# Recurrent-gate matmuls cut to their non-zero rows and paired across PE row groups, with a new PSUM bank layout for the gate outputs

A Trainium2 kernel in raw Bass, reviewed for correctness before it was run.

## The reference

~~~python
import jax, jax.numpy as jnp
from jax import lax
import numpy as np
D_MODEL = 1024
BATCH = 1
SEQ = 256
DEPTH = 2
N_A_LAYERS = DEPTH // 2
N_B_LAYERS = DEPTH - N_A_LAYERS
LRU_WIDTH = D_MODEL * 3 // 2
LRU_BLOCKS = 16
LRU_BLOCK_W = LRU_WIDTH // LRU_BLOCKS
CONV_WIDTH = 4
LRU_C = 8.0
N_Q_HEADS = 16
N_KV_HEADS = 2
GROUP = N_Q_HEADS // N_KV_HEADS
HEAD_DIM = 64
ATT_WIDTH = N_Q_HEADS * HEAD_DIM
WINDOW = 128
BLOCK = 128
EPS = 1e-6
def rmsnorm(x, g):
    x32 = x.astype(jnp.float32)
    y = x32 * lax.rsqrt(jnp.mean(x32 * x32, axis=-1, keepdims=True) + EPS)
    return (y * g.astype(jnp.float32)).astype(x.dtype)
def causal_depthwise_conv(u, w, b):
    r = u.shape[-1]
    out = lax.conv_general_dilated(
        u, w.astype(u.dtype)[:, None, :], window_strides=(1,),
        padding=[(CONV_WIDTH - 1, 0)],
        dimension_numbers=("NWC", "WIO", "NWC"),
        feature_group_count=r)
    return out + b.astype(u.dtype)
def _linear_combine(c1, c2):
    a1, b1 = c1
    a2, b2 = c2
    return a1 * a2, a2 * b1 + b2
def rglru_layer(x, norm_g, w_in, conv_w, conv_b, wr, br, wi, bi, lam, w_out):
    bsz, seq, _ = x.shape
    h = rmsnorm(x, norm_g)
    u = h @ w_in
    xb, gate = u[..., :LRU_WIDTH], u[..., LRU_WIDTH:]
    xb = causal_depthwise_conv(xb, conv_w, conv_b)
    xs = xb.reshape(bsz, seq, LRU_BLOCKS, LRU_BLOCK_W)
    r = jax.nn.sigmoid((jnp.einsum('bshi,hij->bshj', xs, wr).reshape(bsz, seq, LRU_WIDTH) + br).astype(jnp.float32))
    i = jax.nn.sigmoid((jnp.einsum('bshi,hij->bshj', xs, wi).reshape(bsz, seq, LRU_WIDTH) + bi).astype(jnp.float32))
    log_a = -LRU_C * r * jax.nn.softplus(-lam.astype(jnp.float32))
    a = jnp.exp(log_a)
    b = jnp.sqrt(-jnp.expm1(2.0 * log_a)) * (i * xb.astype(jnp.float32))
    _, hs = lax.associative_scan(_linear_combine, (a, b), axis=1)
    y = hs.astype(x.dtype) * jax.nn.silu(gate)
    return x + y @ w_out
def sliding_window_sink_attention(q, k, v, sinks):
    bsz, seq = q.shape[0], q.shape[1]
    nb = seq // BLOCK
    qb = q.reshape(bsz, nb, BLOCK, N_KV_HEADS, GROUP, HEAD_DIM)
    def band(t):
        cur = t.reshape(bsz, nb, BLOCK, N_KV_HEADS, HEAD_DIM)
        prev = jnp.concatenate([jnp.zeros_like(cur[:, :1]), cur[:, :-1]], axis=1)
        return jnp.concatenate([prev, cur], axis=2)
    kb, vb = band(k), band(v)
    scale = HEAD_DIM ** -0.5
    s = jnp.einsum('bnqkgd,bnskd->bnkgqs', qb, kb).astype(jnp.float32) * scale
    qi = jnp.arange(BLOCK)[:, None] + BLOCK
    kj = jnp.arange(2 * BLOCK)[None, :]
    dist = qi - kj
    abs_k = jnp.arange(nb)[:, None, None] * BLOCK - BLOCK + kj[None]
    valid = (dist >= 0)[None] & (dist < WINDOW)[None] & (abs_k >= 0)
    slopes = jnp.exp2(-8.0 * jnp.arange(1, N_Q_HEADS + 1, dtype=jnp.float32) / N_Q_HEADS)
    slopes = slopes.reshape(N_KV_HEADS, GROUP)
    alibi = -slopes[:, :, None, None] * dist.astype(jnp.float32)[None, None]
    s = jnp.where(valid[None, :, None, None], s + alibi[None, None], -jnp.inf)
    sink = sinks.astype(jnp.float32).reshape(N_KV_HEADS, GROUP)[None, None, :, :, None, None]
    m = jnp.maximum(jnp.max(s, axis=-1, keepdims=True), sink)
    p = jnp.exp(s - m)
    denom = jnp.sum(p, axis=-1, keepdims=True) + jnp.exp(sink - m)
    p = (p / denom).astype(v.dtype)
    o = jnp.einsum('bnkgqs,bnskd->bnqkgd', p, vb)
    return o.reshape(bsz, seq, ATT_WIDTH)
def swa_layer(x, k, v, norm_g, w_in, q_norm_g, sinks, w_out):
    bsz, seq, _ = x.shape
    h = rmsnorm(x, norm_g)
    u = h @ w_in
    q, gate = u[..., :ATT_WIDTH], u[..., ATT_WIDTH:]
    q = rmsnorm(q.reshape(bsz, seq, N_Q_HEADS, HEAD_DIM), q_norm_g)
    o = sliding_window_sink_attention(q, k, v, sinks)
    y = o * jax.nn.silu(gate)
    return x + y @ w_out
def first_inputs(seed: int = 0) -> dict:
    key = jax.random.key(seed)
    ks = jax.random.split(key, 20)
    nA, nB, R, D = N_A_LAYERS, N_B_LAYERS, LRU_WIDTH, D_MODEL
    f32 = jnp.float32
    nrm = lambda k, shape, s: jax.random.normal(k, shape, f32) * s
    x = jax.random.normal(ks[0], (BATCH, SEQ, D), f32)
    a_norm_g = 1.0 + nrm(ks[1], (nA, D), 0.02)
    a_w_in = nrm(ks[2], (nA, D, 2 * R), D ** -0.5)
    a_conv_w = nrm(ks[3], (nA, CONV_WIDTH, R), CONV_WIDTH ** -0.5)
    a_conv_b = nrm(ks[4], (nA, R), 0.01)
    a_gate_r_w = nrm(ks[5], (nA, LRU_BLOCKS, LRU_BLOCK_W, LRU_BLOCK_W), LRU_BLOCK_W ** -0.5)
    a_gate_r_b = nrm(ks[6], (nA, R), 0.01)
    a_gate_i_w = nrm(ks[7], (nA, LRU_BLOCKS, LRU_BLOCK_W, LRU_BLOCK_W), LRU_BLOCK_W ** -0.5)
    a_gate_i_b = nrm(ks[8], (nA, R), 0.01)
    a8 = jax.random.uniform(ks[9], (nA, R), f32, 0.9, 0.999)
    a0 = a8 ** (1.0 / LRU_C)
    a_lambda = jnp.log(a0) - jnp.log1p(-a0)
    a_w_out = nrm(ks[10], (nA, R, D), R ** -0.5)
    kv_norm_g = 1.0 + nrm(ks[11], (D,), 0.02)
    w_kv = nrm(ks[12], (D, 2 * N_KV_HEADS * HEAD_DIM), D ** -0.5)
    k_norm_g = 1.0 + nrm(ks[13], (HEAD_DIM,), 0.02)
    b_norm_g = 1.0 + nrm(ks[14], (nB, D), 0.02)
    b_w_in = nrm(ks[15], (nB, D, 2 * ATT_WIDTH), D ** -0.5)
    q_norm_g = 1.0 + nrm(ks[16], (nB, HEAD_DIM), 0.02)
    sinks = nrm(ks[17], (nB, N_Q_HEADS), 0.5)
    b_w_out = nrm(ks[18], (nB, ATT_WIDTH, D), ATT_WIDTH ** -0.5)
    return {"x": x, "a_norm_g": a_norm_g, "a_w_in": a_w_in, "a_conv_w": a_conv_w,
            "a_conv_b": a_conv_b, "a_gate_r_w": a_gate_r_w, "a_gate_r_b": a_gate_r_b,
            "a_gate_i_w": a_gate_i_w, "a_gate_i_b": a_gate_i_b, "a_lambda": a_lambda,
            "a_w_out": a_w_out, "kv_norm_g": kv_norm_g, "w_kv": w_kv, "k_norm_g": k_norm_g,
            "b_norm_g": b_norm_g, "b_w_in": b_w_in, "q_norm_g": q_norm_g, "sinks": sinks,
            "b_w_out": b_w_out}
def first_block(x, a_norm_g, a_w_in, a_conv_w, a_conv_b, a_gate_r_w, a_gate_r_b,
              a_gate_i_w, a_gate_i_b, a_lambda, a_w_out, kv_norm_g, w_kv, k_norm_g,
              b_norm_g, b_w_in, q_norm_g, sinks, b_w_out):
    bsz, seq, _ = x.shape
    k = v = None
    for layer in range(DEPTH):
        if layer < N_A_LAYERS:
            l = layer
            x = rglru_layer(x, a_norm_g[l], a_w_in[l], a_conv_w[l], a_conv_b[l],
                            a_gate_r_w[l], a_gate_r_b[l], a_gate_i_w[l], a_gate_i_b[l],
                            a_lambda[l], a_w_out[l])
            if layer == N_A_LAYERS - 1:
                kv = rmsnorm(x, kv_norm_g) @ w_kv
                kv = kv.reshape(bsz, seq, 2, N_KV_HEADS, HEAD_DIM)
                k = rmsnorm(kv[:, :, 0], k_norm_g)
                v = kv[:, :, 1]
        else:
            l = layer - N_A_LAYERS
            x = swa_layer(x, k, v, b_norm_g[l], b_w_in[l], q_norm_g[l], sinks[l], b_w_out[l])
    return x
DEPTH_2 = 1
N_HEADS_MOBA = 8
N_HEADS_SB = 8
D_MOBA = N_HEADS_MOBA * HEAD_DIM
D_SB = N_HEADS_SB * HEAD_DIM
MOBA_BLOCK = 256
MOBA_TOP_K = 3
Q_CHUNK = 128
ROPE_THETA = 500000.0
ROPE_DIM = HEAD_DIM // 4
D_FF = 2816
FFN_RES = 0.5
D_IN = 3 * D_MOBA + 3 * D_SB + 2 * D_MODEL
NEG = -1e30
def rms_norm(x, g):
    x32 = x.astype(jnp.float32)
    y = x32 * lax.rsqrt(jnp.mean(x32 * x32, axis=-1, keepdims=True) + EPS)
    return y.astype(x.dtype) * g
def swiglu(x, w_gate, w_up, w_down):
    return (jax.nn.silu(x @ w_gate) * (x @ w_up)) @ w_down
def partial_rotary(x, positions):
    half = ROPE_DIM // 2
    inv_freq = ROPE_THETA ** (-jnp.arange(half, dtype=jnp.float32) * 2.0 / ROPE_DIM)
    ang = positions.astype(jnp.float32)[:, None, :, None] * inv_freq
    cos = jnp.cos(ang).astype(x.dtype)
    sin = jnp.sin(ang).astype(x.dtype)
    x1, x2, rest = x[..., :half], x[..., half:ROPE_DIM], x[..., ROPE_DIM:]
    return jnp.concatenate([x1 * cos - x2 * sin, x2 * cos + x1 * sin, rest], axis=-1)
def split_heads(x, n):
    b, t, _ = x.shape
    return x.reshape(b, t, n, HEAD_DIM).transpose(0, 2, 1, 3)
def merge_heads(x):
    b, h, t, d = x.shape
    return x.transpose(0, 2, 1, 3).reshape(b, t, h * d)
def moba_attention(q, k, v):
    B, H, T, hd = q.shape
    nb = -(-T // MOBA_BLOCK)
    pad = nb * MOBA_BLOCK - T
    k_pad = jnp.pad(k, ((0, 0), (0, 0), (0, pad), (0, 0)))
    v_pad = jnp.pad(v, ((0, 0), (0, 0), (0, pad), (0, 0)))
    kb = k_pad.reshape(B, H, nb, MOBA_BLOCK, hd)
    vb = v_pad.reshape(B, H, nb, MOBA_BLOCK, hd)
    k_mean = jnp.mean(kb.astype(jnp.float32), axis=3)
    k_sel = min(MOBA_TOP_K, nb)
    scale = hd ** -0.5
    bi = jnp.arange(B)[:, None, None, None]
    hi = jnp.arange(H)[None, :, None, None]
    offs = jnp.arange(MOBA_BLOCK)
    blk_ids = jnp.arange(nb)
    def chunk(c):
        start = c * Q_CHUNK
        qc = lax.dynamic_slice_in_dim(q, start, Q_CHUNK, axis=2)
        t = start + jnp.arange(Q_CHUNK)
        own = start // MOBA_BLOCK
        gate = jnp.einsum('bhqd,bhnd->bhqn', qc.astype(jnp.float32), k_mean)
        gate = jnp.where(blk_ids < own, gate, NEG)
        _, idx = lax.top_k(gate, k_sel)
        valid = idx < own
        ks = kb[bi, hi, idx]
        vs = vb[bi, hi, idx]
        s_sel = jnp.einsum('bhqd,bhqkld->bhqkl', qc, ks).astype(jnp.float32) * scale
        s_sel = jnp.where(valid[..., None], s_sel, NEG).reshape(B, H, Q_CHUNK, k_sel * MOBA_BLOCK)
        k_own = lax.dynamic_index_in_dim(kb, own, axis=2, keepdims=False)
        v_own = lax.dynamic_index_in_dim(vb, own, axis=2, keepdims=False)
        s_own = jnp.einsum('bhqd,bhld->bhql', qc, k_own).astype(jnp.float32) * scale
        pos_own = own * MOBA_BLOCK + offs
        s_own = jnp.where(pos_own[None, :] <= t[:, None], s_own, NEG)
        p = jax.nn.softmax(jnp.concatenate([s_sel, s_own], axis=-1), axis=-1).astype(v.dtype)
        p_sel = p[..., :k_sel * MOBA_BLOCK].reshape(B, H, Q_CHUNK, k_sel, MOBA_BLOCK)
        p_own = p[..., k_sel * MOBA_BLOCK:]
        return (jnp.einsum('bhqkl,bhqkld->bhqd', p_sel, vs)
                + jnp.einsum('bhql,bhld->bhqd', p_own, v_own))
    out = lax.map(chunk, jnp.arange(T // Q_CHUNK))
    return out.transpose(1, 2, 0, 3, 4).reshape(B, H, T, hd)
def stick_breaking_attention(q, k, v):
    B, H, T, hd = q.shape
    scale = hd ** -0.5
    s_pos = jnp.arange(T)
    def chunk(c):
        start = c * Q_CHUNK
        qc = lax.dynamic_slice_in_dim(q, start, Q_CHUNK, axis=2)
        t = start + jnp.arange(Q_CHUNK)
        z = jnp.einsum('bhqd,bhsd->bhqs', qc, k).astype(jnp.float32) * scale
        past = s_pos[None, :] < t[:, None]
        log_fail = jnp.where(past, jax.nn.log_sigmoid(-z), 0.0)
        later = lax.cumsum(log_fail, axis=3, reverse=True) - log_fail
        w = jnp.where(past, jnp.exp(jax.nn.log_sigmoid(z) + later), 0.0)
        return jnp.einsum('bhqs,bhsd->bhqd', w.astype(v.dtype), v)
    out = lax.map(chunk, jnp.arange(T // Q_CHUNK))
    return out.transpose(1, 2, 0, 3, 4).reshape(B, H, T, hd)
def hybrid_mixer(u, positions, w_in, b_gate, w_branch_moba, w_branch_sb, w_out):
    proj = u @ w_in
    cuts = [D_MOBA, 2 * D_MOBA, 3 * D_MOBA, 3 * D_MOBA + D_SB, 3 * D_MOBA + 2 * D_SB,
            3 * D_MOBA + 3 * D_SB, 3 * D_MOBA + 3 * D_SB + D_MODEL]
    q_a, k_a, v_a, q_b, k_b, v_b, g_a, g_b = jnp.split(proj, cuts, axis=-1)
    q_a = partial_rotary(split_heads(q_a, N_HEADS_MOBA), positions)
    k_a = partial_rotary(split_heads(k_a, N_HEADS_MOBA), positions)
    y_a = merge_heads(moba_attention(q_a, k_a, split_heads(v_a, N_HEADS_MOBA)))
    y_b = merge_heads(stick_breaking_attention(split_heads(q_b, N_HEADS_SB),
                                               split_heads(k_b, N_HEADS_SB),
                                               split_heads(v_b, N_HEADS_SB)))
    gates = jax.nn.sigmoid(jnp.concatenate([g_a, g_b], axis=-1) + b_gate)
    gate_a, gate_b = gates[..., :D_MODEL], gates[..., D_MODEL:]
    merged = gate_a * (y_a @ w_branch_moba) + gate_b * (y_b @ w_branch_sb)
    return merged @ w_out
def second_inputs(seed: int = 0) -> dict:
    key = jax.random.key(seed)
    ks = jax.random.split(key, 18)
    def w(k, shape, fan_in):
        return jax.random.normal(k, shape, jnp.float32) * fan_in ** -0.5
    def gain(k):
        return 1.0 + 0.05 * jax.random.normal(k, (DEPTH_2, D_MODEL), jnp.float32)
    return {
        "x": jax.random.normal(ks[0], (BATCH, SEQ, D_MODEL), jnp.float32),
        "positions": jnp.broadcast_to(jnp.arange(SEQ, dtype=jnp.int32), (BATCH, SEQ)),
        "ffn1_norm": gain(ks[1]),
        "ffn1_w_gate": w(ks[2], (DEPTH_2, D_MODEL, D_FF), D_MODEL),
        "ffn1_w_up": w(ks[3], (DEPTH_2, D_MODEL, D_FF), D_MODEL),
        "ffn1_w_down": w(ks[4], (DEPTH_2, D_FF, D_MODEL), D_FF),
        "mix_norm": gain(ks[5]),
        "w_in": w(ks[6], (DEPTH_2, D_MODEL, D_IN), D_MODEL),
        "b_gate": 0.02 * jax.random.normal(ks[7], (DEPTH_2, 2 * D_MODEL), jnp.float32),
        "w_branch_moba": w(ks[8], (DEPTH_2, D_MOBA, D_MODEL), D_MOBA),
        "w_branch_sb": w(ks[9], (DEPTH_2, D_SB, D_MODEL), D_SB),
        "w_out": w(ks[10], (DEPTH_2, D_MODEL, D_MODEL), D_MODEL),
        "ffn2_norm": gain(ks[11]),
        "ffn2_w_gate": w(ks[12], (DEPTH_2, D_MODEL, D_FF), D_MODEL),
        "ffn2_w_up": w(ks[13], (DEPTH_2, D_MODEL, D_FF), D_MODEL),
        "ffn2_w_down": w(ks[14], (DEPTH_2, D_FF, D_MODEL), D_FF),
        "final_norm": 1.0 + 0.05 * jax.random.normal(ks[15], (D_MODEL,), jnp.float32),
    }
def second_block(x, positions, ffn1_norm, ffn1_w_gate, ffn1_w_up, ffn1_w_down, mix_norm, w_in,
              b_gate, w_branch_moba, w_branch_sb, w_out, ffn2_norm, ffn2_w_gate, ffn2_w_up,
              ffn2_w_down, final_norm):
    h = x
    for l in range(DEPTH_2):
        h = h + FFN_RES * swiglu(rms_norm(h, ffn1_norm[l]), ffn1_w_gate[l], ffn1_w_up[l], ffn1_w_down[l])
        h = h + hybrid_mixer(rms_norm(h, mix_norm[l]), positions, w_in[l], b_gate[l],
                             w_branch_moba[l], w_branch_sb[l], w_out[l])
        h = h + FFN_RES * swiglu(rms_norm(h, ffn2_norm[l]), ffn2_w_gate[l], ffn2_w_up[l], ffn2_w_down[l])
    return rms_norm(h, final_norm)
def setup_inputs(seed=0):
    out = dict(first_inputs(seed))
    for name, value in second_inputs(seed + 1).items():
        if name != "x":
            out[name + "_2"] = value
    return out
def reference(
    x, a_norm_g, a_w_in, a_conv_w, a_conv_b, a_gate_r_w, a_gate_r_b, a_gate_i_w, a_gate_i_b,
    a_lambda, a_w_out, kv_norm_g, w_kv, k_norm_g, b_norm_g, b_w_in, q_norm_g, sinks, b_w_out,
    positions_2, ffn1_norm_2, ffn1_w_gate_2, ffn1_w_up_2, ffn1_w_down_2, mix_norm_2, w_in_2,
    b_gate_2, w_branch_moba_2, w_branch_sb_2, w_out_2, ffn2_norm_2, ffn2_w_gate_2, ffn2_w_up_2,
    ffn2_w_down_2, final_norm_2,
):
    x = first_block(
        x, a_norm_g, a_w_in, a_conv_w, a_conv_b, a_gate_r_w, a_gate_r_b, a_gate_i_w, a_gate_i_b,
        a_lambda, a_w_out, kv_norm_g, w_kv, k_norm_g, b_norm_g, b_w_in, q_norm_g, sinks,
        b_w_out,
    )
    return second_block(
        x, positions_2, ffn1_norm_2, ffn1_w_gate_2, ffn1_w_up_2, ffn1_w_down_2, mix_norm_2,
        w_in_2, b_gate_2, w_branch_moba_2, w_branch_sb_2, w_out_2, ffn2_norm_2, ffn2_w_gate_2,
        ffn2_w_up_2, ffn2_w_down_2, final_norm_2,
    )
_drawn_inputs = setup_inputs
def setup_inputs(seed=0):
    import zlib
    import numpy as np
    out = dict(_drawn_inputs(seed))
    spreads = {}
    factors = {'a_norm_g': 5.197,
     'a_gate_r_b': 8.0,
     'a_gate_i_b': 8.0,
     'kv_norm_g': 8.0,
     'k_norm_g': 8.0,
     'b_norm_g': 8.0,
     'q_norm_g': 8.0,
     'sinks': 41.343,
     'ffn1_norm_2': 21.744,
     'mix_norm_2': 21.824,
     'b_gate_2': 200.0,
     'ffn2_norm_2': 23.864}
    for name, (base, spread) in spreads.items():
        noise = np.random.default_rng([zlib.crc32(name.encode()), seed]).standard_normal(out[name].shape)
        drawn = base * np.exp(spread * noise) if base else spread * noise
        out[name] = __import__('jax').numpy.asarray(drawn.astype(out[name].dtype))
    for name, factor in factors.items():
        out[name] = (out[name] * factor).astype(out[name].dtype)
    return out
~~~

## The kernel before

This version passed the check below.

Parts that the change does not touch are left out, as marked.

~~~python
from contextlib import ExitStack
import numpy as np
import concourse.bass as bass
from concourse import mybir
F32 = mybir.dt.float32
F32R = mybir.dt.float32r
I32 = mybir.dt.int32
ACT = mybir.ActivationFunctionType
ALU = mybir.AluOpType
AX = mybir.AxisListType
P = 128
T = 256
TB = T // P
D = 1024
KD = D // P
LRU = 1536
LT = LRU // P
LB = 96
LG = 4
CONV = 4
LRU_C = 8.0
HD = 64
NQ = 16
NH = 8
DFF = 2816
FT = DFF // P
EPS = 1e-6
SCALE = HD ** -0.5
FFN_RES = 0.5
SLOPES = [float(np.float32(2.0 ** (-8.0 * (h + 1) / NQ))) for h in range(NQ)]
SC = T + P
BIG = 1e30
TWO_PI = 2.0 * np.pi
ROUND = 1.5 * 2.0 ** 23
TURN_1 = 6.28125
TURN_2 = float(np.float32(np.round((TWO_PI - TURN_1) * 2.0 ** 19) / 2.0 ** 19))
TURN_PARTS = [TURN_1, TURN_2, TWO_PI - TURN_1 - TURN_2]
PI_LOW = float(np.nextafter(np.float32(np.pi), np.float32(0)))
HALF = 4 * T
RING = 4
GATE_COLS = 896
GATE_TILES = [(0, 0, 0), (1, 0, 256), (0, 1, 128), (1, 1, 384), (2, 1, 640), (1, 2, 512), (2, 2, 768)]
GATE_PIECES = [(0, 0, 96, 0, 0), (1, 0, 32, 96, 96), (1, 32, 64, 0, 256 + 96),
               (2, 0, 64, 64, 256 + 192), (2, 64, 32, 0, 640 + 64), (3, 0, 96, 32, 640 + 160)]
C_X, C_G, C_AO, C_KV, C_Q, C_BG, C_BO, C_F1, C_D1 = 0, 6, 12, 18, 19, 23, 27, 31, 53
C_MIX, C_BR, C_WO, C_F2, C_D2, C_END = 64, 84, 88, 92, 114, 125
H_RI = [8, 14, 16, 18]
def half_of(chunk):
    return 2 * chunk + 2 * sum(h <= 2 * chunk + 2 * g for g, h in enumerate(H_RI))
CONV_W, CONV_B, BR, BI, LAM = 0, 48, 60, 72, 84
ROWS_A = 96
KV_G, B_G, F1_G, MIX_G, F2_G, FIN_G, B_GATE, K_G, Q_G = 0, 8, 16, 24, 32, 40, 48, 64, 65
ROWS_B = 66
ROT = 8
IDENT, TRI, DIST, CMASK, SBMASK, FREQ = 0, 128, 256, 512, 768, 1152
N_CONST = FREQ + ROT
HEAD_ROOT = {5: (0, 1), 6: (2,), 8: (3,), 10: (4,)}
HEAD_TURN = {6: (0, 1), 8: (2,), 10: (3,), 11: (4,)}
SWA_FILL = {0: 10, 1: 11, 2: 12, 3: 13, 5: 14, 8: 15, 12: 16, 16: 17}
SWA_HI = {1: 11, 2: 12, 4: 13, 6: 14, 11: 15, 12: 16}
SWA_LO = {2: 11, 3: 12, 7: 13, 10: 14, 12: 15, 15: 16}
LAG = 4
MIX_TURN = {5: 0, 6: 1, 7: 2, 8: 3}
MOBA_FILL = [1] * 12
STICK_FILL = [1, 2, 2, 1, 1, 2, 1, 1, 2, 1, 0, 2, 0]
def fill(counts, first, r):
    return range(first + sum(counts[:r]), first + sum(counts[:r + 1]))
def swa_bank(s):
    return 0 if s == 2 else 4 + s % 2
MERGED = [(0, 1), (1, 1), (2, 2), (4, 2), (6, 2)]
TOKEN_BANKS = [(0, 0), (0, 1), (1, 0), (1, 1)]
def mix_bank(c):
    return 7 if c == 2 else 4 + c % 2
def constants():
    c = np.zeros((P, N_CONST), np.float32)
    p = np.arange(P)[:, None]
    j = np.arange(P)[None, :]
    c[:, IDENT:IDENT + P] = p == j
    c[:, TRI:TRI + P] = p >= j
    k = np.arange(T)[None, :]
    dist = P + p - k
    c[:, DIST:DIST + T] = np.where((dist >= 0) & (dist < P), dist, np.float32(1e33))
    c[:, CMASK:CMASK + T] = np.where(dist >= 0, 0.0, -BIG)
    past = np.where(p < j, 0.0, -BIG)
    c[:, SBMASK:SBMASK + P] = past
    c[:, SBMASK + T:SBMASK + SC] = past
    c[:, FREQ:FREQ + ROT] = np.float32(500000.0) ** (-np.arange(ROT, dtype=np.float32) * np.float32(2.0) / np.float32(2 * ROT))
    return c
def build(nc, I, out):
    ctx = ExitStack()
    with ctx:
        def sb(name, shape, dt=F32):
            return ctx.enter_context(nc.sbuf_tensor(name, shape, dt))
        def sem(name):
            return ctx.enter_context(nc.semaphore(name))
        stage = sb("stage", [P, 2, 2, HALF])
        w_hi = sb("w_hi", [P, RING, HALF], F32R)
        w_lo = sb("w_lo", [P, RING, HALF], F32R)
        gate_st = sb("gate_st", [P, 2, 2, GATE_COLS])
        xres = sb("xres", [P, KD, T])
        a_hi = sb("a_hi", [P, 30, T], F32R)
        a_lo = sb("a_lo", [P, 30, T], F32R)
        arena = sb("arena", [P, 62, T])
        rows_n = sb("rows_n", [KD, P])
        rows_a = sb("rows_a", [ROWS_A, P])
        rows_b = sb("rows_b", [ROWS_B, P])
        par_n = sb("par_n", [P, KD])
        par_a = sb("par_a", [P, ROWS_A])
        par_b = sb("par_b", [P, ROWS_B])
        con = sb("con", [P, N_CONST])
        ones = sb("ones", [P, P])
        eps = sb("eps", [P, 1])
        pos = sb("pos", [P, TB], I32)
        angle = sb("angle", [P, 3, TB * ROT])
        sink = sb("sink", [P, NQ])
        cosine = sb("cosine", [P, TB, 2 * ROT])
        sine = sb("sine", [P, TB, 2 * ROT])
        half_pi = sb("half_pi", [P, 1])
        q_gain = sb("q_gain", [P, 1])
        lam = sb("lam", [P, 8, LT])
        n_ms = sb("n_ms", [P, TB])
        n_std = sb("n_std", [P, TB])
        n_rstd = sb("n_rstd", [P, TB])
        spread = sb("spread", [P, T])
        fin_gain = sb("fin_gain", [P, D])
        fin_ms, fin_ba = sb("fin_ms", [P, 4]), sb("fin_ba", [P, TB])
        head_sq = sb("head_sq", [P, 5 * 8])
        head_std = sb("head_std", [P, 5 * 8])
        head_inv = sb("head_inv", [P, 5 * 8])
        top = sb("top", [P, 2 * (NQ + NH)])
        ntop = sb("ntop", [P, 2 * (NQ + NH)])
        rsum = sb("rsum", [P, 2 * (NQ + NH)])
        esink = sb("esink", [P, 2 * (NQ + NH)])
        rden = sb("rden", [P, 2 * (NQ + NH)])
        bank = [ctx.enter_context(nc.psum_tensor(f"bank{b}", [P, 512], F32)) for b in range(8)]
# ... lines 136 to 138 left out
        SQ, XNF = 24, 32
        XB, GATE, RR, II, AA = 0, 12, 24, 36, 48
# ... lines 141 to 181 left out
        def source(n):
            for g, h in enumerate(H_RI):
                if n in (h, h + 1):
                    return (gate_st, gate_hi)[g // 2][:, g % 2, n - h, :], gate_in[g // 2], 16 * 2 * len(GATE_PIECES)
# ... lines 186 to 212 left out
        GAINS = [par_n[:, :]] + [par_b[:, g:g + KD] for g in (KV_G, B_G, F1_G, MIX_G, F2_G, FIN_G)]
# ... lines 214 to 273 left out
        def _(pool):
# ... lines 275 to 278 left out
            pool.memset(tiles(AA, 14), 0.0).then_inc(set_done, 1)
            for pair, place in enumerate((gate_st, gate_hi)):
                pool.wait_ge(set_done, 4 + pair)
                for w, name in enumerate(("a_gate_r_w", "a_gate_i_w")):
                    blocks = I[name][0].rearrange("(g b) i j -> b i g j", b=4)
                    for b, r, n, p, c in GATE_PIECES:
# ... lines 285 to 298 left out
            pool.dma_start(pos[:, :], I["positions_2"].rearrange("o (b p) -> p (o b)", p=P),
                           allow_slow_non_contiguous=True).then_inc(pos_in, 16)
            pool.dma_start(sink[:, :], I["sinks"].to_broadcast([P, NQ])).then_inc(sink_in, 16)
            pool.wait_ge(xbl, 6)
            for g in range(LG):
                pool.wait_ge(ri_sig, 2 * g + 2)
                pool.tensor_tensor(tiles(II + 3 * g, 3), tiles(II + 3 * g, 3), tiles(XB + 3 * g, 3), ALU.mult)\
                    .then_inc(lru_bx, 1)
            for g in range(LG):
# ... lines 308 to 311 left out
            for g in range(LG):
                pool.wait_ge(lru_s, g + 1)
                pool.wait_ge(lru_bx, g + 1)
                i3 = tiles(II + 3 * g, 3)
                pool.tensor_tensor(i3, i3, tiles(RR + 3 * g, 3), ALU.mult).then_inc(lru_b, 1)
            for g in range(LG - 1):
                pool.wait_ge(lru_h, g + 1)
# ... lines 319 to 358 left out
        def _(pe):
            SPLIT = ((w_hi, a_hi), (w_hi, a_lo), (w_lo, a_hi))
            def passes(dst, slot, c, k, start, stop):
                for n, (w, a) in enumerate(SPLIT):
                    mm = pe.matmul(dst, w[:, slot, c:c + P],
                                   a[:, k, :] if isinstance(k, int) else wide(a[:, bass.ds(k, 1), :]),
                                   start=start and n == 0, stop=stop and n == 2, skip_group_check=True)
                return mm
            def by_token(dst, slot, c, n, k, tb, start, stop):
                for i, (w, a) in enumerate(SPLIT):
                    mm = pe.matmul(dst, a[:, k, tb * P:(tb + 1) * P], w[:, slot, c:c + n],
                                   start=start and i == 0, stop=stop and i == 2, skip_group_check=True)
                return mm
            def col_half(chunk, h, b, first_tile=0, normed=None, ready=None, token=False):
                half = half_of(chunk) + h
                pe.wait_ge(w_done, half + 1 if ready is None else ready)
                for kk in range(4):
# ... lines 376 to 378 left out
                    if token:
                        for tb in range(TB):
                            mm = by_token(bank[b][:, tb * T:(tb + 1) * T], half % RING, kk * T, T,
                                          first_tile + k, tb, k == 0 and tb == 0, k == KD - 1)
                        continue
                    for m in range(2):
                        mm = passes(bank[b][:, m * T:(m + 1) * T], half % RING, kk * T + m * P,
                                    first_tile + k, k == 0 and m == 0, k == KD - 1)
                mm.then_inc(ring_free, 1)
            def col_chunk(chunk, b, **kw):
                for h in range(2):
                    col_half(chunk, h, b, **kw)
            def row_half(chunk, h, k, acc=(0, 1, 2, 3), first=False, last=None, ready=None, later=None):
                half = half_of(chunk) + h
                pe.wait_ge(w_done, half + 1 if ready is None else ready)
                for m in range(KD):
                    if later is not None and m == KD // 2:
                        pe.wait_ge(*later)
                    mm = passes(bank[acc[m // 2]][:, (m % 2) * T:(m % 2 + 1) * T], half % RING, m * P, k,
                                first and m % 2 == 0, last is not None)
                    if last is not None and m in (1, 3, 5):
                        mm.then_inc(last, 1)
                mm.then_inc(ring_free, 1)
            def token_bank(tb, h):
                return bank[2 * tb + h]
            def row_by_token(half, k, tb, h):
                slot, t, c = half % RING, slice(tb * P, (tb + 1) * P), slice(h * 512, (h + 1) * 512)
                for w, a in ((w_hi, a_lo), (w_lo, a_hi), (w_hi, a_hi)):
                    mm = pe.matmul(token_bank(tb, h)[:, :], a[:, k, t], w[:, slot, c], start=False, stop=w is w_hi and a is a_hi,
                                   skip_group_check=True)
                return mm
            def down_by_token(c_down, first):
                pe.wait_ge(x_ready, 20)
                for tb, h in TOKEN_BANKS:
                    for q in range(4):
                        pe.matmul(token_bank(tb, h)[:, q * P:(q + 1) * P], xres[:, 4 * h + q, tb * P:(tb + 1) * P], ident,
                                  is_transpose=True, start=q == 0, stop=False, skip_group_check=True)
                for c in range(10):
                    pe.wait_ge(ff_lo, first + c + 1)
                    for r in range(2):
                        half = half_of(c_down + c) + r
                        pe.wait_ge(w_done, half + 1)
                        for tb, h in TOKEN_BANKS:
                            mm = row_by_token(half, 8 + 2 * c + r, tb, h)
                        mm.then_inc(ring_free, 1)
                pe.wait_ge(ff_lo, first + 11)
                half = half_of(c_down + 10)
                pe.wait_ge(w_done, half + 2)
                for tb, h in TOKEN_BANKS:
                    row_by_token(half, 28, tb, h)
                    row_by_token(half + 1, 29, tb, h).then_inc(fin_acc, 1)
            def row_tail(chunk, k, acc=(0, 1, 2, 3), last=None):
                half = half_of(chunk)
                pe.wait_ge(w_done, half + 2)
                for b in range(4):
                    for h in range(2):
                        for m in (2 * b, 2 * b + 1):
                            mm = passes(bank[acc[b]][:, (m % 2) * T:(m % 2 + 1) * T], (half + h) % RING, m * P, k + h,
                                        False, h == 1)
                        if b == 3:
                            mm.then_inc(ring_free, 1)
                    if b < 3:
                        mm.then_inc(last, 1)
            def mean_squares(n, b):
                pe.wait_ge(sq_sum, n)
                for tb in range(TB):
                    mm = pe.matmul(bank[b][:, tb:tb + 1], tiles(SQ)[:, tb * P:(tb + 1) * P], ones[:, 0:1],
                                   start=True, stop=True)
                mm.then_inc(ms_ready, 1)
            def roots(n, b):
                pe.wait_ge(rstd_ready, n + 1)
                for tb in range(TB):
                    mm = pe.matmul(bank[b][:, tb * P:(tb + 1) * P], n_rstd[:, tb:tb + 1].to_broadcast([P, P]),
                                   ident, start=True, stop=True)
                mm.then_inc(rb_ready, 1)
            pe.wait_ge(id_in, 16)
            pe.wait_ge(rows_n_in, 16)
            pe.transpose(bank[5][:, 0:KD], rows_n[:, :], con[0:KD, IDENT:IDENT + KD]).then_inc(par_t, 1)
            pe.wait_ge(x_in, 16)
            xtok = tiles(0, 8).rearrange("p (b d) -> p b d", b=TB)
            for m in range(KD):
                for tb in range(TB):
                    c = (m % 2) * T + tb * P
                    mm = pe.transpose(bank[m // 2][:, c:c + P], xtok[:, tb, m * P:(m + 1) * P], ident)
                if m % 2:
                    mm.then_inc(acc_done, 1)
                if m == 3:
                    roots(0, 6)
            def gates(g):
                banks = ((0, 1, 2), (3, 6, 7))[g % 2]
                for w in range(2):
                    half = H_RI[g] + w
                    pe.wait_ge(w_done, half + 1)
                    if w == 0:
                        pe.wait_ge(xbl, (3 * g + 2) // 2 + 1)
                        if g == 1:
                            pe.wait_ge(par_ready, 2)
                        if g >= 2:
                            pe.wait_ge(ri_sig, 2 * (g - 1))
                    done = [0, 0, 0]
                    for k, m, c in GATE_TILES:
                        q = 3 * w + m
                        done[m] += 1
                        mm = passes(bank[banks[q // 2]][:, (q % 2) * T:(q % 2 + 1) * T], half % RING, c, 8 + 3 * g + k,
                                    done[m] == 1 and q % 2 == 0, done[m] == (2, 3, 2)[m])
                    mm.then_inc(ring_free, 1)
            for c in range(6):
                if c == 1:
                    pe.wait_ge(par_ready, 1)
                if c >= 2:
                    pe.wait_ge(conv_x, 2 * (c - 1))
                col_chunk(C_X + c, 4 + c % 2, normed=0)
                if c == 0:
                    pe.wait_ge(rows_a_in, 16 * 5)
                    pe.wait_ge(x_ready, 4)
                    pe.transpose(bank[3][:, 0:ROWS_A], rows_a[:, :], con[0:ROWS_A, IDENT:IDENT + ROWS_A])\
                        .then_inc(par_t, 1)
                if c == 3:
                    gates(0)
            for g in range(1, LG):
                gates(g)
            pe.wait_ge(conv_x, LT)
            for c in range(6):
                if 2 <= c < 5:
                    pe.wait_ge(gate_raw, c - 1)
                if c == 5:
                    pe.wait_ge(lru_silu, 4)
                col_chunk(C_G + c, 4 + c % 2)
                if c == 2:
                    pe.wait_ge(ri_sig, 2 * LG)
                    pe.wait_ge(rows_b_in, 16 * 11)
                    pe.transpose(bank[6][:, 0:ROWS_B], rows_b[:, :], con[0:ROWS_B, IDENT:IDENT + ROWS_B])\
                        .then_inc(par_t, 1)
            for c in range(5):
                for h in range(2):
                    pe.wait_ge(y_lo, (2 * c + h) // 3 + 1)
                    row_half(C_AO + c, h, 8 + 2 * c + h, first=c == 0 and h == 0)
            pe.wait_ge(y_lo, LG)
            row_tail(C_AO + 5, 18, last=acc_done)
            def head_turn(n):
                pe.wait_ge(hn_tok, n + 1)
                if n >= 2:
                    pe.wait_ge(hn_done, n - 1)
                src = k_twice if n == 0 else by_tok(n)
                for m in range(2):
                    for tb in range(TB):
                        mm = pe.transpose(bank[6 + n % 2][:, m * T + tb * P:m * T + (tb + 1) * P],
                                          src[:, tb * T + m * P:tb * T + (m + 1) * P], ident)
                mm.then_inc(hn_turn, 1)
            def swa_half(j):
                s, h = divmod(j, 2)
                if h == 0 and s >= 3:
                    last = {3: 1, 4: 0}.get(s, s - 2)
                    if last < 5:
                        pe.wait_ge(tok_raw, last + 1)
                    else:
                        pe.wait_ge(q_raw, last - 4)
                    if last == 0:
                        pe.wait_ge(v_raw, 2)
                if s == 0:
                    col_half(C_KV, h, 4, first_tile=8, normed=1, token=True)
                else:
                    col_half(C_KV + s, h, swa_bank(s), normed=2 if s == 1 else None, token=s < 5)
            pe.wait_ge(con_in, 16)
            for j in range(min(SWA_FILL.values())):
                swa_half(j)
                if j == 3:
                    mean_squares(1, 2)
                if j == 4:
                    roots(1, 3)
                for n in HEAD_TURN.get(j, ()):
                    head_turn(n)
            def scores_of_two(n, q, k, t):
                if n < NQ:
                    pe.wait_ge(hn_done, 2 + n // 4)
                if n >= 2:
                    pe.wait_ge(s_max, 2 * n)
                for c, w, keys in ((0, P, P), (P, T, T)):
                    for i in range(2):
                        r = slice(i * HD, (i + 1) * HD)
                        mm = pe.matmul(bank[i][:, c:c + w], q[r, t * T + c:t * T + c + P], k[r, 0:keys],
                                       start=True, stop=True)
                        if c:
                            mm.then_inc(s_done, 1)
            def turn(n):
                pe.wait_ge(p_norm, 2 * n + 2)
                if n >= 2:
                    pe.wait_ge(t_out, n - 1)
                p = score_buf(n)
                for c in range(3):
                    mm = pe.transpose(bank[2 + n % 2][:, c * P:(c + 1) * P], p[:, c * P:(c + 1) * P], ident)
                mm.then_inc(t_done, 1)
            def values_of_two(n, o, v, w):
                c = (n // 2 % 2) * T
                for i in range(2):
                    pe.matmul(bank[o][i * HD:(i + 1) * HD, c:c + T], v[i][0], w[i][:, 0:T], start=True, stop=False,
                              skip_group_check=True)
                for i in range(2):
                    pe.matmul(bank[o][i * HD:(i + 1) * HD, c + P:c + T], v[i][1], w[i][:, T:SC], start=False, stop=True,
                              skip_group_check=True).then_inc(o_done, 1)
            def gated_out(c, h):
                if c == 0 and h == 0:
# ... lines 581 to 648 left out
            VALUES = (4, 5, 10, 11)
# ... lines 650 to 695 left out
            for r in range(NH + 5):
                if r < NH:
# ... lines 698 to 700 left out
                    s = slice((r % 2) * HD, (r % 2 + 1) * HD)
                    pe.matmul(z[:, 0:T], k[s, 0:P], q[s, 0:T], start=True, stop=True)
                    pe.matmul(z[:, T:SC], k[s, P:T], q[s, P:T], start=True, stop=True).then_inc(z_done, 1)
                if r == 2:
                    pe.wait_ge(t_out, NQ + NH)
                if r == 5:
                    pe.wait_ge(m_val, 4)
                if 2 <= r < NH + 2:
# ... lines 709 to 712 left out
                    sums, sp_n = bank[2 + n % 2], stick_sp(n)
                    pe.matmul(sums[:, 0:SC], con[:, TRI:TRI + P], sp_n, start=True, stop=False, skip_group_check=True)
                    pe.matmul(sums[:, P:T], ones[:, :], sp_n[:, T:SC], start=False, stop=True, skip_group_check=True)\
                        .then_inc(c_done, 1)
                if r >= 5 and r % 2 == 0:
# ... lines 718 to 744 left out
        @block.scalar
        def _(act):
            def f(out_, in_, func, **kw):
                return nc.scalar.activation(out_, in_, func, **kw)
            def hi(n, i=0, step=0):
                if n >= half_of(C_END):
                    return
                src, landed, count = source(n)
                act.wait_ge(landed, count + i * (16 * step // 4))
                if n >= RING:
                    act.wait_ge(ring_free, n - RING + 1 + i * step)
                f(w_hi[:, n % RING, 0:src.shape[-1]], src, ACT.Copy).then_inc(hi_done, 1)
            def root(n):
                act.wait_ge(ms_ready, TB + n)
                f(n_std[:, :], bank[2][:, 0:TB], ACT.Sqrt, scale=1.0 / D, bias=eps[:, 0:1])\
                    .then_inc(std_ready, 1)
            def gained_hi(s, dst, k):
                f(a_hi[:, dst + k, :], xres[:, k, :], ACT.Identity, scale=GAINS[s][:, k:k + 1]).then_inc(xh_ready, 1)
            def norm(n, half, sets):
                act.preload_act_table(ACT.Sqrt)
                for h in range(2):
                    hi(half + h)
                for b in range(4):
                    act.wait_ge(x_ready, 4 * n + b + 1)
                    for k in (2 * b, 2 * b + 1):
                        gained_hi(*sets[0], k)
                    if b == 3:
                        hi(half + 2)
                    f(tiles(SQ + 2 * b, 2), wide(xres[:, 2 * b:2 * b + 2, :]), ACT.Square).then_inc(sq_ready, 1)
                hi(half + 3)
                for s, dst in sets[1:]:
                    for k in range(KD):
                        gained_hi(s, dst, k)
            act.preload_act_table(ACT.Sqrt)
            act.wait_ge(rows_n_in, 16)
            for first, name, n in ((CONV_B, "a_conv_b", LT), (BR, "a_gate_r_b", LT), (BI, "a_gate_i_b", LT),
                                   (LAM, "a_lambda", LT)):
                act.dma_start(rows_a[first:first + n, :], I[name].rearrange("o (k p) -> (o k) p", p=P))\
                    .then_inc(rows_a_in, 16)
            act.dma_start(rows_a[CONV_W:CONV_W + CONV * LT, :],
                          I["a_conv_w"].rearrange("o c (k p) -> (o c k) p", p=P)).then_inc(rows_a_in, 16)
            act.wait_ge(set_done, 3)
            act.wait_ge(x_in, 16)
            f(tiles(SQ, 4), tiles(0, 4), ACT.Square, accum_out=n_ms[:, 0:1]).then_inc(ms_ready, 1)
            act.wait_ge(ms_ready, 2)
            f(n_std[:, :], n_ms[:, :], ACT.Sqrt, scale=1.0 / D, bias=eps[:, 0:1]).then_inc(std_ready, 1)
            def normalised_hi(k):
                act.wait_ge(xn_ready, k + 1)
                f(a_hi[:, k, :], tiles(XNF + k), ACT.Copy).then_inc(xh_ready, 1)
            def input_out(b):
                f(wide(xres[:, 2 * b:2 * b + 2, :]), bank[b][:, :], ACT.Copy).then_inc(x_ready, 1)
            hi(0)
            for k in range(KD):
                normalised_hi(k)
                if k == 1:
                    hi(1)
                if k == 5:
                    hi(2)
                if k in (3, 4, 6, 7):
                    input_out((3, 4, 6, 7).index(k))
            hi(3)
            def xb_hi(c):
                act.wait_ge(conv_x, 2 * c + 2)
                f(wide(a_hi[:, 8 + 2 * c:10 + 2 * c, :]), tiles(XB + 2 * c, 2), ACT.Copy).then_inc(xbh, 1)
            x_end = {half_of(c) + 1: c for c in range(6)}
            gate_end = {H_RI[g] + 1: g for g in range(LG)}
            for n in range(half_of(C_G)):
                if n - 1 in x_end:
                    xb_hi(x_end[n - 1])
                if n == 7:
                    f(lam[:, 0, :], par_a[:, LAM:LAM + LT], ACT.Abs).then_inc(lam_e, 1)
                    act.wait_ge(lam_e, 1)
                    f(lam[:, 1, :], lam[:, 0, :], ACT.Exp, scale=-1.0).then_inc(lam_e, 1)
                if n not in x_end:
                    hi(n + 4)
                act.wait_ge(ring_free, n + 1)
                if n in x_end:
                    c = x_end[n]
                    if c == 0:
                        act.wait_ge(par_ready, 2)
                    for m in range(2):
                        t = 2 * c + m
                        f(tiles(XB + t), bank[4 + c % 2][:, m * T:(m + 1) * T], ACT.Identity,
                          scale=par_a[:, CONV_W + 3 * LT + t:CONV_W + 3 * LT + t + 1],
                          bias=par_a[:, CONV_B + t:CONV_B + t + 1]).then_inc(conv_b, 1)
                    hi(n + 4)
                if n in gate_end:
                    g = gate_end[n]
                    for q in range(6):
                        w, t = q // 3, 3 * g + q % 3
                        b = bank[((0, 1, 2), (3, 6, 7))[g % 2][q // 2]]
                        y = f(tiles((RR, II)[w] + t), b[:, (q % 2) * T:(q % 2 + 1) * T], ACT.Sigmoid,
                              bias=par_a[:, (BR, BI)[w] + t:(BR, BI)[w] + t + 1])
                        if q % 3 == 2:
                            y.then_inc(ri_sig, 1)
            def decay(g):
                act.wait_ge(ri_sig, 2 * g + 1)
                for m in range(3):
                    t = 3 * g + m
                    s = f(tiles(AA + t), tiles(RR + t), ACT.Exp, scale=lam[:, 7, t:t + 1])
                s.then_inc(lru_a, 1)
                for m in range(3):
                    t = 3 * g + m
                    s = f(tiles(RR + t), tiles(RR + t), ACT.Tanh, scale=lam[:, 7, t:t + 1])
                s.then_inc(lru_t, 1)
            def lru_root(g):
                act.wait_ge(lru_m, g + 1)
                f(tiles(RR + 3 * g, 3), tiles(RR + 3 * g, 3), ACT.Sqrt, scale=-1.0).then_inc(lru_s, 1)
            act.wait_ge(lam_ready, 1)
            for g in range(LG):
                decay(g)
                hi(24 + g)
            act.preload_act_table(ACT.Sqrt)
            lru_root(0)
            hi(28)
            lru_root(1)
            lru_root(2)
            hi(29)
            lru_root(3)
            hi(30)
            act.preload_act_table(ACT.Silu)
            def silu(c):
                if c < 3:
                    act.wait_ge(gate_raw, c + 1)
                    f(tiles(GATE + 2 * c, 2), tiles(GATE + 2 * c, 2), ACT.Silu).then_inc(lru_silu, 1)
                else:
                    act.wait_ge(ring_free, 22 + 2 * c)
                    f(tiles(GATE + 2 * c, 2), bank[4 + c % 2][:, :], ACT.Silu).then_inc(lru_silu, 1)
            def y_up(g):
                act.wait_ge(y_f, g + 1)
                f(wide(a_hi[:, 8 + 3 * g:11 + 3 * g, :]), tiles(XB + 3 * g, 3), ACT.Copy).then_inc(y_hi, 1)
            for c in range(4):
                silu(c)
            hi(31)
            hi(32)
            y_up(0)
            silu(4)
            hi(33)
            y_up(1)
            silu(5)
            hi(34)
            hi(35)
            y_up(2)
            y_up(3)
            for n in range(36, 40):
                hi(n)
            for n in range(40, 44):
                hi(n)
            norm(1, half_of(C_KV), [(1, 8), (2, 0)])
            def tok_out(n):
                act.wait_ge(ring_free, half_of(C_KV) + 2 + 2 * n)
                if n >= 3:
                    act.wait_ge(hn_turn, n - 1)
                w = P if n == 0 else T
                for tb in range(TB):
                    y = f(by_tok(n)[:, tb * w:(tb + 1) * w], bank[swa_bank(n)][:, tb * T:tb * T + w], ACT.Identity,
                          scale=n_rstd[:, tb:tb + 1])
                y.then_inc(tok_raw, 1)
                act.wait_ge(tok_raw, n + 1)
                if n >= 2:
                    act.wait_ge(hn_sum, n - 1)
                f(tok_sq(n), by_tok(n), ACT.Square).then_inc(hn_sq, 1)
            def head_root(n):
                act.wait_ge(hn_sum, n + 1)
                f(head_std[:, head_cols(n)], head_sq[:, head_cols(n)], ACT.Sqrt, scale=1.0 / HD, bias=eps[:, 0:1])\
                    .then_inc(hn_std, 1)
            def head_out(n):
                act.wait_ge(hn_turn, n + 1)
                f(tiles(41, 2) if n == 0 else tiles(2 * n - 2, 2), bank[6 + n % 2][:, :], ACT.Identity,
                  scale=par_b[:, K_G:K_G + 1] if n == 0 else q_gain[:, 0:1]).then_inc(hn_done, 1)
            act.wait_ge(qg_ready, 1)
            def swa_slot(j):
                if j == 3:
                    root(1)
                if j == 4:
                    act.wait_ge(rstd_ready, 2)
                    tok_out(0)
                    tok_out(1)
                for n in HEAD_ROOT.get(j, ()):
                    head_root(n)
                if j in (5, 7, 9):
                    tok_out(j // 2)
# ... lines 927 to 1031 left out
            H_M = half_of(C_MIX)
# ... lines 1033 to 1079 left out
            H_B = half_of(C_BR)
            for m in range(2 * KD):
                f(tiles(32 + m), tiles(32 + m), ACT.Sigmoid, bias=par_b[:, B_GATE + m:B_GATE + m + 1]).then_inc(g_sig, 1)
                if m % 4 == 3:
                    hi(H_B + 4 + m // 4)
            hi(H_B + 8)
            hi(H_B + 9)
            for i, (t, n) in enumerate(MERGED):
                act.wait_ge(mg_f, i + 1)
                f(wide(a_hi[:, 16 + t:16 + t + n, :]), tiles(t, n), ACT.Copy).then_inc(mg_hi, 1)
# ... lines 1090 to 1121 left out
        def _(dve):
            def lo(n, i=0, step=0):
# ... lines 1124 to 1127 left out
                dve.wait_ge(hi_done, n + 1 + i * step)
                dve.tensor_tensor(w_lo[:, n % RING, 0:w], src, w_hi[:, n % RING, 0:w].bitcast(F32), ALU.subtract)\
                    .then_inc(w_done, 1)
            def low(dst, src, n):
# ... lines 1132 to 1136 left out
            NEXT = [0, C_KV, C_F1, C_MIX, C_F2, C_END]
# ... lines 1138 to 1271 left out
            def lru_square(g):
                dve.wait_ge(lru_t, g + 1)
                dve.wait_ge(lru_aa, g + 1)
                r = tiles(RR + 3 * g, 3)
                dve.scalar_tensor_tensor(r, tiles(XB + 3 * g, 3), 1.0, r, ALU.add, ALU.mult).then_inc(lru_m, 1)
            def lru_scan(g):
                dve.wait_ge(lru_b, g + 1)
                dve.wait_ge(lru_a, g + 1)
                for m in range(3):
                    t = 3 * g + m
                    s = dve.tensor_tensor_scan(tiles(XB + t), tiles(AA + t), tiles(II + t), 0.0, ALU.mult, ALU.add)
                s.then_inc(lru_h, 1)
            def gate_out(c):
# ... lines 1285 to 1374 left out
            def masked_max(n, bias, floor):
# ... lines 1376 to 1378 left out
                s, ps = score_buf(n), bank[n % 2]
                for q, (c, w) in enumerate(((0, P), (P, T))):
                    dve.tensor_tensor_reduce(s[:, c:c + w], ps[:, c:c + w], bias[:, T - w:T], 1.0, floor, ALU.add, ALU.max,
                                             accum_out=top[:, 2 * n + q:2 * n + q + 1]).then_inc(s_max, 1)
# ... lines 1383 to 1407 left out
            for r in range(NQ + 2):
# ... lines 1409 to 1411 left out
                if r >= 2:
                    inverse_sum(r - 2, True)
                if r in SWA_LO:
                    swa_slot(SWA_LO[r])
# ... lines 1416 to 1512 left out
            H_M = half_of(C_MIX)
# ... lines 1514 to 1585 left out
            H_B = half_of(C_BR)
# ... lines 1587 to 1659 left out
_INS = ["x", "a_norm_g", "a_w_in", "a_conv_w", "a_conv_b", "a_gate_r_w", "a_gate_r_b", "a_gate_i_w", "a_gate_i_b",
# ... lines 1661 to 1664 left out
def kernel(**inputs):
# ... lines 1666 to 1672 left out
    for name, a in arrays.items():
        args[name] = nc.dram_tensor(name, a.shape, _mybir.dt.from_np(a.dtype), kind="ExternalInput").ap()
    out = nc.dram_tensor("out", (1, T, D), _mybir.dt.float32, kind="ExternalOutput").ap()
# ... lines 1676 to 1679 left out
~~~

## The change

The block-diagonal recurrence and input gates have 96-wide blocks, so four of the seven 128x128 weight tiles are non-zero only in a band of 32 or 64 rows, or fill the array only in part. The change contracts over just those rows for the off-diagonal tiles and issues them in alternating pairs on disjoint row groups. To keep the two outputs of a pair in different PSUM banks, each output tile m now owns one bank, with the r gate in its first half and the i gate in its second. The sigmoid reads on ScalarE follow the new layout.

~~~diff
--- before.py
+++ after.py
@@ -38,9 +38,10 @@
 PI_LOW = float(np.nextafter(np.float32(np.pi), np.float32(0)))
 HALF = 4 * T
 RING = 4
 GATE_COLS = 896
-GATE_TILES = [(0, 0, 0), (1, 0, 256), (0, 1, 128), (1, 1, 384), (2, 1, 640), (1, 2, 512), (2, 2, 768)]
+GATE_TILES = [((0, 0, 0, 0, 128),), ((1, 0, 256, 0, 64), (0, 1, 128, 96, 128)), ((1, 1, 384, 0, 128),),
+              ((1, 2, 512, 64, 128), (2, 1, 640, 0, 32)), ((2, 2, 768, 0, 128),)]
 GATE_PIECES = [(0, 0, 96, 0, 0), (1, 0, 32, 96, 96), (1, 32, 64, 0, 256 + 96),
                (2, 0, 64, 64, 256 + 192), (2, 64, 32, 0, 640 + 64), (3, 0, 96, 32, 640 + 160)]
 C_X, C_G, C_AO, C_KV, C_Q, C_BG, C_BO, C_F1, C_D1 = 0, 6, 12, 18, 19, 23, 27, 31, 53
 C_MIX, C_BR, C_WO, C_F2, C_D2, C_END = 64, 84, 88, 92, 114, 125
@@ -475,13 +476,16 @@
                             pe.wait_ge(par_ready, 2)
                         if g >= 2:
                             pe.wait_ge(ri_sig, 2 * (g - 1))
                     done = [0, 0, 0]
-                    for k, m, c in GATE_TILES:
-                        q = 3 * w + m
-                        done[m] += 1
-                        mm = passes(bank[banks[q // 2]][:, (q % 2) * T:(q % 2 + 1) * T], half % RING, c, 8 + 3 * g + k,
-                                    done[m] == 1 and q % 2 == 0, done[m] == (2, 3, 2)[m])
+                    for together in GATE_TILES:
+                        for _, m, _, _, _ in together:
+                            done[m] += 1
+                        for n, (wt, a) in enumerate(SPLIT):
+                            for k, m, c, r0, r1 in together:
+                                mm = pe.matmul(bank[banks[m]][:, w * T:(w + 1) * T], wt[r0:r1, half % RING, c:c + P],
+                                               a[r0:r1, 8 + 3 * g + k, :], start=w == 0 and done[m] == 1 and n == 0,
+                                               stop=done[m] == (2, 3, 2)[m] and n == 2, skip_group_check=True)
                     mm.then_inc(ring_free, 1)
             for c in range(6):
                 if c == 1:
                     pe.wait_ge(par_ready, 1)
@@ -831,10 +835,10 @@
                 if n in gate_end:
                     g = gate_end[n]
                     for q in range(6):
                         w, t = q // 3, 3 * g + q % 3
-                        b = bank[((0, 1, 2), (3, 6, 7))[g % 2][q // 2]]
-                        y = f(tiles((RR, II)[w] + t), b[:, (q % 2) * T:(q % 2 + 1) * T], ACT.Sigmoid,
+                        b = bank[((0, 1, 2), (3, 6, 7))[g % 2][q % 3]]
+                        y = f(tiles((RR, II)[w] + t), b[:, w * T:(w + 1) * T], ACT.Sigmoid,
                               bias=par_a[:, (BR, BI)[w] + t:(BR, BI)[w] + t + 1])
                         if q % 3 == 2:
                             y.then_inc(ri_sig, 1)
             def decay(g):
~~~

## The check

The check is the build for the chip, then a run in the instruction-level simulator with its race detector on. The run must end, and the outputs must be finite and agree with the reference within bounds. The ways it can end:

A. it passes
B. a data race: two accesses to the same memory (SBUF, PSUM or DRAM) that nothing orders, a PSUM bank conflict among them
C. a semaphore race: a wait that different increments can meet, or an increment or clear that is not ordered with a wait and can change what the wait sees
D. deadlock or hang: instructions wait on each other for ever, whether the build finds the cycle, the simulator stops, or the run times out
E. NaN or inf turns up in an output or on the way
F. wrong values: finite, but they differ from the reference by more than the check allows
G. a read of memory that was never written or still holds another tile's data, or an access out of bounds
H. the build refuses the kernel: no space, an operand or instruction that the hardware rules do not allow, or a check of the builder such as low-precision accumulation
I. the chip stops the program with an error

## The review, before the run

**Row bands against the weight layout.** `GATE_PIECES` puts block 1 at partitions 96–127, columns 96–191, and at partitions 0–63, columns 352–447. Block 2 lies at partitions 64–127, columns 448–543, and at partitions 0–31, columns 704–799.
- Tile (1,0), columns 256–383, is non-zero only in rows 0–63. The code uses `0, 64`.
- Tile (0,1), columns 128–255, is non-zero only in rows 96–127. The code uses `96, 128`.
- Tile (1,2), columns 512–639, is non-zero only in rows 64–127. The code uses `64, 128`.
- Tile (2,1), columns 640–767, is non-zero only in rows 0–31. The code uses `0, 32`.

The dropped products are all with zeros, so the sums are those of the old code.

**Concurrent PE writes.** Different row tiles may not write one bank at the same time (Trainium skill, "PSUM — Partial Sum Buffer").
- Pair one writes m=0 and m=1. Pair two writes m=2 and m=1. `bank[banks[m]]` makes these distinct banks.
- Bank m=1 is written by rows 96–127, then by the full-height (1,1), then by rows 0–31. The full-height matmul uses every row group and separates the two bands.
- Bank m=2 goes from rows 64–127 to full height. Bank m=0 goes from full height to rows 0–63. No two disjoint bands meet in one bank.

**Written bits.** `start=w == 0 and done[m] == 1 and n == 0` fires once per bank and group.
- For m=0 it fires at (0,0), for m=1 at (0,1), for m=2 at (1,2). Each has 128 output columns, so all four quadrants are cleared.
- The w=1 matmuls have no start. They find the bits of columns T..2T clear, so the first overwrites and the rest accumulate.
- `done` is incremented before a pair's passes, but the two m values of a pair differ, so the counts stay right. Totals are 2, 3, 2, matching the `stop` test.

**Bank reuse.** `banks[2]` is now written during w=0 instead of only w=1.
- For g=0 that is bank 2. Its transposed x was drained before PE passed `pe.wait_ge(x_ready, 4)` at c == 0.
- For g=1 it is bank 7, and no earlier use is visible. Bank 6 was already written in w=0 before the change. Bank 3 is still guarded by `par_ready` 2.
- For g=2 and g=3, `pe.wait_ge(ri_sig, 2 * (g - 1))` waits for 2 and 4, which covers both gates of the group that last held the banks.

**ScalarE reader.** PE writes `bank[banks[m]][:, w*T:(w+1)*T]`. ACT reads `[q % 3]` and `w * T` with t = 3g + q%3, which is the same map. The read happens only at n = `H_RI[g]+1`, after `ring_free` n+1, so both gates are complete. `ri_sig` still rises twice per group in the order RR, II.

**Semaphores.** `mm.then_inc(ring_free, 1)` sits on the last pass of (2,2), a full-height matmul. Matmuls finish in program order, so it covers the banded ones. There is still one increment per half, so the ring counts do not move.

**Operands and reads.** Both operands of each matmul share the slice `r0:r1`, so their start partitions agree. `xbl`, `w_done` and the ring slots cover the same data as before. No new memory is read.

**Least trusted place.** The slice `96:128` on float32r operands deserves the least trust. The visible row-banded matmuls (`scores_of_two`, stick-breaking) start at 0 or 64 and use float32 data. This is the first visible start at 96, the first 32-row band, and the first banded float32r matmul; no explicit tile position is given. The Trainium skill page "TensorE: Matmul & The Clock Gate" lists 0/32/64/96 as row positions and reports four 32-row tiles running, so the hardware allows it. A builder rule on the default tile position or on float32r could still refuse it, and nothing shown closes that.

The order of the additions into each output m does not change.

Chances: A 0.56, B 0.05, C 0.01, D 0.01, E 0.01, F 0.03, G 0.01, H 0.31, I 0.01.

Forecast: A.

## The result

The version failed with a data race.

~~~text
PsumBankConflict: PSUM bank conflict (core 0): PE WRITE(bank1) and the earlier PE WRITE(bank1) both use PSUM bank 1, partitions 0-31, and nothing orders them: the earlier instruction is PE instruction #221 and engine PE is only synchronized with PE instructions through #140. PSUM collision: two Tensor Engine matmuls from different row tiles (stationary operands at SBUF partitions 96 and 0, tiling mode 32x128) write the same PSUM bank quadrant (partitions 0-127 and 0-127) without ordering. The PE array runs different row tiles of one tiling mode concurrently; on trn2 this is NRT error 1004 (PSUM_COLLISION) at 4 or more fp32 columns per matmul and silently wrong sums at 1-2 columns. Order the two with a semaphore wait, or put them on different banks. (neuron-cc's scheduler fences such pairs, in a pass concourse does not run; Tile serializes the accesses to each PSUM bank.)
Prior Instruction I-1063 :  PE Matmult out=[dt.float32@bank1_set:[[512, 128], [1, 256]]] in=[dt.float32r@a_hi_set+739328:[[7680, 32], [1, 256]], dt.float32r@w_lo_set+393344:[[4096, 32], [1, 128]]] start_tensor_calc=False stop_tensor_calc=False tile_size=(32, 128) tile_position=(96, 0) 
Current Instruction I-1068 :  PE Matmult out=[dt.float32@bank1_set:[[512, 128], [1, 256]]] in=[dt.float32r@a_hi_set+2560:[[7680, 32], [1, 256]], dt.float32r@w_hi_set+640:[[4096, 32], [1, 128]]] start_tensor_calc=False stop_tensor_calc=False tile_size=(32, 128) tile_position=(0, 0) 
~~~

## The repair

A later version passed the same check. Against the failing version:

~~~diff
--- before.py
+++ after.py
@@ -33,20 +33,20 @@
 TWO_PI = 2.0 * np.pi
 ROUND = 1.5 * 2.0 ** 23
 TURN_1 = 6.28125
 TURN_2 = float(np.float32(np.round((TWO_PI - TURN_1) * 2.0 ** 19) / 2.0 ** 19))
 TURN_PARTS = [TURN_1, TURN_2, TWO_PI - TURN_1 - TURN_2]
 PI_LOW = float(np.nextafter(np.float32(np.pi), np.float32(0)))
 HALF = 4 * T
 RING = 4
 GATE_COLS = 896
-GATE_TILES = [((0, 0, 0, 0, 128),), ((1, 0, 256, 0, 64), (0, 1, 128, 96, 128)), ((1, 1, 384, 0, 128),),
-              ((1, 2, 512, 64, 128), (2, 1, 640, 0, 32)), ((2, 2, 768, 0, 128),)]
+GATE_TILES = [((0, 0, 0, 0, 128),), ((0, 1, 128, 0, 128),), ((1, 1, 384, 0, 128),), ((2, 2, 768, 0, 128),),
+              ((1, 0, 256, 0, 64), (1, 2, 512, 64, 128)), ((2, 1, 640, 0, 128),)]
 GATE_PIECES = [(0, 0, 96, 0, 0), (1, 0, 32, 96, 96), (1, 32, 64, 0, 256 + 96),
                (2, 0, 64, 64, 256 + 192), (2, 64, 32, 0, 640 + 64), (3, 0, 96, 32, 640 + 160)]
 C_X, C_G, C_AO, C_KV, C_Q, C_BG, C_BO, C_F1, C_D1 = 0, 6, 12, 18, 19, 23, 27, 31, 53
 C_MIX, C_BR, C_WO, C_F2, C_D2, C_END = 64, 84, 88, 92, 114, 125
 H_RI = [8, 14, 16, 18]
 def half_of(chunk):
     return 2 * chunk + 2 * sum(h <= 2 * chunk + 2 * g for g, h in enumerate(H_RI))
 CONV_W, CONV_B, BR, BI, LAM = 0, 48, 60, 72, 84
 ROWS_A = 96
~~~

## Why

**The two instructions.** Both are found in `GATE_TILES` from the operand offsets in the message.

- The earlier instruction reads `a_hi_set+739328`. With 7680 elements per partition, 96 × 7680 = 737280, and the remaining 2048 is tile 8. `w_lo_set+393344` is 96 × 4096 + 128, so slot 0, column 128. This is `(0, 1, 128, 96, 128)` in its last pass `(w_lo, a_hi)`.
- The current instruction reads `a_hi_set+2560`, tile 10, and `w_hi_set+640`, slot 0, column 640. This is `(2, 1, 640, 0, 32)` in its first pass.
- Tiles 8 and 10 under `8 + 3 * g + k` give g = 0. Slot 0 is half 8, so w = 0.

Both tuples have m = 1. `bank[banks[m]][:, w * T:(w + 1) * T]` therefore sends both to the first half of bank 1, partitions 0–127.

**The order of issue.** After I-1063 come three full-height passes of (1,1) and the first pass of (1,2), then (2,1). That is five instructions, which agrees with I-1068 if the numbers run on.

The new slices `r0:r1` turn the two matmuls into 32x128 row tiles at positions 96 and 0. The PE array may run different row tiles of one tiling mode concurrently, and these two write the same bank and quadrants. `gates` waits only at the head of each w, never between entries of `GATE_TILES`. The tool confirms it: PE is "only synchronized with PE instructions through #140", and the earlier matmul is #221. The full-height matmuls in between are not counted as ordering. In the version before, every gate matmul was full height, so none of them was a row tile.

The same meeting stands in both w of every g, and the code has a second one between the two w. The 0–31 band of w = 0 is followed by the 96–127 band of w = 1 in the same bank, with no wait but the one on `w_done` between. The run stopped before it could show that.

**The repair.** The `GATE_TILES` edit is the whole of it, and within it the row ranges matter: (0,1) and (2,1) go back to `0, 128`. Bank m=1 then receives only full-height matmuls. The one banded pair left is (1,0) on rows 0–63 and (1,2) on rows 64–127, which write `banks[0]` and `banks[2]`. Each of those banks sees full height and a single row tile, for both w and every g. The extra rows hold zeros, so the sums are unchanged.

This removes the condition the message names, with no wait and no checker setting. It gives up the narrowing of two tiles.

Moving (2,2) ahead of the pair and (2,1) to the end does not bear on the conflict. Together with the wider (0,1) it makes the first write of each bank full height, and `ring_free` still rises on a full-height matmul. The per-m bank layout and the ScalarE reads stayed as they were and are not at fault.

By the message's rule, making only one of (0,1) and (2,1) full height would leave bank m=1 with a single 32-row tile and should also pass: not run. The tool itself suggests a semaphore wait between the two matmuls or different banks for them: neither was run.

**Not settled.** No run shows whether these two matmuls would overlap in time on silicon with three full-height matmuls between them.

## On a chip

The Trainium skill page "PSUM — Partial Sum Buffer" says that two row tiles of one tiling mode writing one bank and quadrant at the same time raise error 1004 at four or more fp32 columns, and each matmul here writes 256. For this exact pair, harm on a chip is possible but not shown: three full-height matmuls lie between the two, and nothing shown says whether those keep them from overlapping or whether the checker is only cautious here.

## The review in hindsight

The review knew the rule and applied it to the right bank. The step that went wrong is: "Bank m=1 is written by rows 96–127, then by the full-height (1,1), then by rows 0–31. The full-height matmul uses every row group and separates the two bands." It took a matmul lying between two others for an order between them, and neither a page nor a line of code was named for that. The claim that ends the next bullet, "No two disjoint bands meet in one bank", rests on the same separation; from w = 0 to w = 1 not even a full-height write of bank m=1 lies between its two bands.

The check before any run was to list, per m, the row ranges in `GATE_TILES`. For m=1 they include `96, 128` and `0, 32`, with no `pe.wait_ge` inside the `together` loop. The PSUM page leaves synchronisation between row tiles on one bank to software, so an unsynchronised pair had to stay open. The second meeting, from the last band of w = 0 to the first of w = 1, was not traced.

The largest doubt went to the build refusing a start at partition 96. The message shows `tile_position=(96, 0)` on an instruction that had been built and simulated, so that worry was unfounded. The run stopped in the first gate half, before any ScalarE read of the gates and before any comparison of values, so it says little about the rest; the repaired version passed with the start expression, the ScalarE map and the `ring_free` increment unchanged.

## What to carry to other kernels

When a matmul is narrowed to a band of 32 or 64 contraction rows, it becomes a row tile, and the race detector does not count program order on the PE as order between its PSUM writes and those of another row tile of the same mode. For every PSUM bank, list the row ranges of all matmuls that write it, across accumulation groups that share the bank and not only within a pair. If two different row tiles appear, treat them as unordered until something shown orders them: the tool suggests different banks or a semaphore wait, and the repair here went back to full height. Full-height matmuls between them did not satisfy the race detector here, and nothing here shows that row tiles of different modes are safe together.
